# A change to a kernel

A Trainium2 kernel in raw Bass. Each change is traced through the code before it is run; then its result is given, and at the end why.

## The inputs

From the reference program:

~~~python
D_MODEL = 2048
BATCH = 1
SEQ = 256
DEPTH = 2
N_MIXERS = 2
HEAD_DIM = 128
N_QK_HEADS = D_MODEL // HEAD_DIM
N_V_HEADS = 2 * N_QK_HEADS
QK_DIM = N_QK_HEADS * HEAD_DIM
V_DIM = N_V_HEADS * HEAD_DIM
GDN_CONV_DIM = 2 * QK_DIM + V_DIM
GDN_PROJ_DIM = GDN_CONV_DIM + V_DIM + 4 * N_V_HEADS
SHORT_CONV_WIDTH = 5
CHUNK = 64
CONF_WIDTH = 31
FFN_HIDDEN = (8 * D_MODEL + 3 * 256 - 1) // (3 * 256) * 256
N_GDN_LAYERS = (DEPTH + 1) // 2
N_CONF_LAYERS = DEPTH // 2
RMS_EPS = 1e-6
LN_EPS = 1e-5
L2_EPS = 1e-6
kernel_name = "hybrid_gdn_conformer_encoder"
_drawn_inputs = setup_inputs
def setup_inputs(seed: int = 0) -> dict:
    key = jax.random.key(seed)
    ks = iter(jax.random.split(key, 32))
    f32 = jnp.float32
    nrm = lambda shape, s: jax.random.normal(next(ks), shape, f32) * s
    D = D_MODEL
    dt = jnp.exp(jax.random.uniform(next(ks), (N_GDN_LAYERS, 2, N_V_HEADS), f32,
                                    float(np.log(1e-3)), float(np.log(1e-1))))
    return {
        "x": nrm((BATCH, SEQ, D), 1.0),
        "c": nrm((BATCH, D), 1.0),
        "ada_w": nrm((DEPTH, D, 6 * D), 0.5 * D ** -0.5),
        "ada_b": nrm((DEPTH, 6 * D), 0.02),
        "norm_w": 1.0 + nrm((DEPTH, 4, D), 0.1),
        "gdn_in_w": nrm((N_GDN_LAYERS, D, GDN_PROJ_DIM), D ** -0.5),
        "gdn_conv_w": nrm((N_GDN_LAYERS, SHORT_CONV_WIDTH, GDN_CONV_DIM), SHORT_CONV_WIDTH ** -0.5),
        "gdn_A_log": jnp.log(jax.random.uniform(next(ks), (N_GDN_LAYERS, 2, N_V_HEADS), f32, 1.0, 16.0)),
        "gdn_dt_bias": dt + jnp.log(-jnp.expm1(-dt)),
        "gdn_norm_w": 1.0 + nrm((N_GDN_LAYERS, HEAD_DIM), 0.1),
        "gdn_out_w": nrm((N_GDN_LAYERS, V_DIM, D), V_DIM ** -0.5),
        "cf_pw1_w": nrm((N_CONF_LAYERS, D, 2 * D), D ** -0.5),
        "cf_pw1_b": nrm((N_CONF_LAYERS, 2 * D), 0.02),
        "cf_dw_w": nrm((N_CONF_LAYERS, CONF_WIDTH, D), CONF_WIDTH ** -0.5),
        "cf_dw_b": nrm((N_CONF_LAYERS, D), 0.02),
        "cf_ln_w": 1.0 + nrm((N_CONF_LAYERS, D), 0.1),
        "cf_ln_b": nrm((N_CONF_LAYERS, D), 0.02),
        "cf_pw2_w": nrm((N_CONF_LAYERS, D, D), D ** -0.5),
        "cf_pw2_b": nrm((N_CONF_LAYERS, D), 0.02),
        "ffn_in_w": nrm((DEPTH, D, 2 * FFN_HIDDEN), D ** -0.5),
        "ffn_out_w": nrm((DEPTH, FFN_HIDDEN, D), FFN_HIDDEN ** -0.5),
    }
def setup_inputs(seed=0):
    import zlib
    import numpy as np
    out = dict(_drawn_inputs(seed))
    spreads = {}
    factors = {'cf_pw1_b': 5.313, 'cf_dw_b': 3.037, 'cf_ln_b': 5.366, 'cf_pw2_b': 3.136}
    for name, (base, spread) in spreads.items():
        noise = np.random.default_rng([zlib.crc32(name.encode()), seed]).standard_normal(out[name].shape)
        drawn = base * np.exp(spread * noise) if base else spread * noise
        out[name] = __import__('jax').numpy.asarray(drawn.astype(out[name].dtype))
    for name, factor in factors.items():
        out[name] = (out[name] * factor).astype(out[name].dtype)
    return out
~~~

## The kernel

This version passes the check below. Parts that the changes do not touch are left out, as marked.

~~~python
import concourse.bass as bass
from concourse import mybir
from contextlib import ExitStack, contextmanager
P = 128
D = 2048
T = 256
TT = T // P
KC = D // P
NSL = 512
KT = 4
TILE = KT * NSL
HQ, HV = 16, 32
# ... lines 13 to 15 left out
NZ = VD // NSL
TAPS = 5
CTAPS = 31
TAPS_S = tuple(range(6)) + tuple(range(CTAPS - 6, CTAPS))
# ... lines 20 to 23 left out
NBLK = T // 32
RMS_EPS, LN_EPS, L2_EPS = 1e-6, 1e-5, 1e-6
class Tally:
    def __init__(self, sem, n=0):
        self.sem, self.n, self.off = sem, n, 0
    def inc(self, instruction):
        instruction.then_inc(self.sem, 1)
        self.n += 1
    def at(self):
        return self.n + self.off
    def wait(self, engine):
        engine.wait_ge(self.sem, self.at())
# ... lines 36 to 43 left out
def build(nc, x_in, c_in, ada_w, ada_b, norm_w, gdn_in_w, gdn_conv_w, gdn_A_log, gdn_dt_bias,
# ... lines 45 to 50 left out
    ds = bass.ds
    MUL, ADD, SUB, MIN = ALU.mult, ALU.add, ALU.subtract, ALU.min
    G_BA = 0
    G_QKV = 1
    G_Z = G_QKV + 4 * NQKV
    G_GO = G_Z + 4 * NZ
    G_F0 = G_GO + 8 * 4
# ... lines 58 to 67 left out
    stack = ExitStack()
    with stack:
        def sb(name, shape, dt=F32, at=stack):
            return at.enter_context(nc.sbuf_tensor(name, shape, dt))
        def sem(name):
            return stack.enter_context(nc.semaphore(name))
        def dram(name, shape):
            return nc.dram_tensor(name, shape, F32, kind="Internal").ap()
        d_qkn = dram("d_qkn", (2 * HQ, P, T))
# ... lines 77 to 84 stand in the diff
        wraw = sb("wraw", [P, 4, TILE])
        whi = sb("whi", [P, 2, TILE], F32R)
        wlo = sb("wlo", [P, 2, TILE], F32R)
        ident = sb("ident", [P, P])
        ones = sb("ones", [P, P])
        NV_NORM, NV_ADAB, NV_C, NV_CONV, NV_DW, NV_CF = 0, 128, 320, 336, 656, 1152
# ... lines 91 to 99 left out
        ada_st = ExitStack()
        aring = sb("aring", [P, 2, D], at=ada_st)
        aacc = sb("aacc", [P, 2, D], at=ada_st)
        p1 = ExitStack()
        p0 = ExitStack()
        aring0 = sb("aring0", [P, 4, D], at=p0)
        p0.close()
        h_hi = sb("h_hi", [P, KC, T], F32R, at=p1)
        h_lo = sb("h_lo", [P, KC, T], F32R, at=p1)
        hf = sb("hf", [P, 2, 4, T], at=p1)
        p1a = ExitStack()
# ... lines 111 to 114 left out
        cv = sb("cv", [P, 2, 4, T], at=p1)
        sv = sb("sv", [P, 4, T], at=p1)
        sq = sb("sq", [P, 4, T], at=p1)
        rn = sb("rn", [P, 4, T], at=p1)
        kn = sb("kn", [P, 4, T], at=p1)
        kst = sb("kst", [P, 4, T], at=p1)
        zw = sb("zw", [P, TT, NSL], at=p1)
        kks = sb("kks", [P, 4, TT, 32], at=p1)
        ba = sb("ba", [P, TT, P], at=p1)
# ... lines 124 to 169 stand in the diff
        yg = sb("yg", [P, TT, D], at=p2)
        cwb0 = sb("cwb0", [P, D], at=p2)
        dump0 = oT[:, 0:2, :].rearrange("p a t -> p (a t)")
        p2.close()
        p3 = ExitStack()
        aring3 = sb("aring3", [P, 2, D], at=p3)
        aacc3 = sb("aacc3", [P, 2, D], at=p3)
        h_hi3 = sb("h_hi3", [P, KC, T], F32R, at=p3)
        h_lo3 = sb("h_lo3", [P, KC, T], F32R, at=p3)
        hf3 = sb("hf3", [P, 2, 4, T], at=p3)
        y = sb("y", [P, TT, D], at=p3)
        cwb = sb("cwb", [P, D], at=p3)
        p3a = ExitStack()
        sg = sb("sg", [P, TT, NSL], at=p3a)
        gg = sb("gg", [P, TT, NSL], at=p3a)
        g_hi = sb("g_hi", [P, 4, T], F32R, at=p3a)
        g_lo = sb("g_lo", [P, 4, T], F32R, at=p3a)
        p3a.close()
        p4 = ExitStack()
        ev4 = sb("ev4", [P, 2, TT, NSL], at=p4)
        lnst = sb("lnst", [P, 2, T], at=p4)
        sg4 = sb("sg4", [P, 4, T], at=p4)
        glu = sb("glu", [P, 4, T], at=p4)
# ... lines 193 to 195 left out
        dwa = aacc3[:, 0, 0:4 * T].rearrange("p (b t) -> p b t", b=4)
        pw2b = ev4[:, :, :, :].rearrange("p a t n -> p (a t n)")
        dwo = y[:, :, :].rearrange("p a (k t) -> p (a k) t", t=T)
        psg = stack.enter_context(nc.psum_tensor("psg", [P, 2, TT, NSL], F32))
        pst = stack.enter_context(nc.psum_tensor("pst", [P, 4, T], F32))
        psn = stack.enter_context(nc.psum_tensor("psn", [P, 4, T], F32))
        ps_w = psg[:, 1, :, :].rearrange("p a (b m) -> p (a b) m", m=P)
# ... lines 203 to 258 left out
        cw_out = sem("cw_out")
        cw_land = sem("cw_land")
        gw_land = sem("gw_land")
        c_land = sem("c_land")
        c_init = sem("c_init")
# ... lines 264 to 272 stand in the diff
        ex_done = sem("ex_done")
        d0_done, d1_done = sem("d0_done"), sem("d1_done")
        la_done = sem("la_done")
        aq_done = sem("aq_done")
        lm_done = sem("lm_done")
        w_done, wt_done, t_done, t64_done = (sem(n) for n in ("w_done", "wt_done", "t_done", "t64_done"))
        rv_done = sem("rv_done")
        y_done, yc_done, h_done, s_done, u_done, uc_done = (sem(n) for n in ("y_done", "yc_done", "h_done", "s_done", "u_done", "uc_done"))
        x_done, r2_done = sem("x_done"), sem("r2_done")
        o_done, osq_done, oms_done, oln_done, ors_done, on_done, og_done, ot_done, oT_done = (
            sem(n) for n in ("o_done", "osq_done", "oms_done", "oln_done", "ors_done", "on_done", "og_done", "ot_done", "oT_done"))
        osp_hi, osp_lo = sem("osp_hi"), sem("osp_lo")
        g_tr, g_hi_ok, g_lo_ok, y_zero = (sem(n) for n in ("g_tr", "g_hi_ok", "g_lo_ok", "y_zero"))
        dwp_ok, dwa_ok = sem("dwp_ok"), sem("dwa_ok")
        t_a, t_g, sg_ok, glu_ok, dw_ok = (sem(n) for n in ("t_a", "t_g", "sg_ok", "glu_ok", "dw_ok"))
        ln_p, ln_v, ln_s = sem("ln_p"), sem("ln_v"), sem("ln_s")
# ... lines 289 to 318 stand in the diff
            return ap.rearrange("p (j n) -> p j n", n=NSL)
        gdn_in, gdn_out = gdn_in_w[0], gdn_out_w[0]
        pw1, pw2 = cf_pw1_w[0], cf_pw2_w[0]
        @block.sync
        def _(sp):
            def load_w(g, slot, src, dst=None):
                if not isinstance(g, int) or g >= 4:
                    sp.wait_ge(w_lo, g - 3)
                sp.dma_start(tile4(wraw[:, slot, :]) if dst is None else dst, src).then_inc(w_land[slot], 16)
            def load_ada(a, ring, flat, k):
# ... lines 329 to 331 left out
                if not isinstance(a, int) or a >= 2:
                    sp.wait_ge(a_used, a - 1)
                sp.dma_start(ring[:, slot, :], ada_w[layer][ds(k * P, P), ds(part * D, D)]).then_inc(a_land[slot], 16)
# ... lines 335 to 341 left out
            for r0, src in ((0, norm_w.rearrange("l n (k p) -> (l n k) p", p=P)),
# ... lines 343 to 345 left out
                sp.dma_start(stage[0:src.shape[0], r0, :], src).then_inc(vec_land, 16)
# ... lines 347 to 356 left out
            for src in (cf_pw1_b, cf_dw_b, cf_ln_w, cf_ln_b):
                s = src.rearrange("a (k p) -> (a k) p", p=P)
                sp.dma_start(stage[r0:r0 + s.shape[0], 11, :], s).then_inc(vec_land, 16)
                r0 += s.shape[0]
            for j in range(4):
                sp.dma_start(gwb[:, j, :], gdn_norm_w[0].partition_broadcast(P)).then_inc(gw_land, 16)
# ... lines 363 to 375 left out
            with sp.Fori(0, NQKV // 2 - 1) as i:
                for s in range(2):
                    load_qkv(2 * i + s + 2)
            for part, z0 in ((3, 0), (4, 4)):
                with sp.Fori(0, 2) as i:
# ... lines 381 to 385 left out
            load_w(G_GO, G_GO % 4, rows4(gdn_out, 0, 0))
            sp.wait_ge(w_used, G_GO)
# ... lines 388 to 394 left out
            sp.dma_start(ba2[:, :, :], d_ba.rearrange("t p n -> p t n")).then_inc(c_land, 16)
            sp.dma_start(alog[:, 0, :], gdn_A_log[0].rearrange("a b -> (a b)").partition_broadcast(P)).then_inc(c_land, 16)
            sp.dma_start(alog[:, 1, :], gdn_dt_bias[0].rearrange("a b -> (a b)").partition_broadcast(P)).then_inc(c_land, 16)
            sp.dma_start(skk[:, :, :].rearrange("p a b -> p (a b)"), d_kk.rearrange("p a b -> p (a b)")).then_inc(c_land, 16)
            sp.wait_ge(c_v, C_ROWS)
# ... lines 400 to 418 stand in the diff
            def load_z(h):
                sp.dma_start(zt[:, :, :, :].rearrange("p t a m -> p t (a m)"),
                             d_z[:, :, ds(2 * P * h, 2 * P)].rearrange("t p n -> p t n")).then_inc(z_land, 16)
# ... lines 422 to 429 stand in the diff
                    load_qk(h + 2)
                if nxt:
                    sp.wait_ge(rv_done, 4 * (h + 1))
                    load_v(h + 1)
                    sp.wait_ge(t64_done, h + 1)
                    load_inv(h + 1)
                if z:
                    if not isinstance(h, int) or h > 1:
                        sp.wait_ge(og_done, h - 1)
                    load_z(h - 1)
# ... lines 440 to 448 stand in the diff
                core_loads(h)
            core_loads(HQ - 2, r=False)
            core_loads(HQ - 1, nxt=False, r=False)
            core_loads(HQ, nxt=False, r=False)
            sp.wait_ge(oT_done, HQ)
            for j in range(1, 8):
                load_w(G_GO + j, (G_GO + j) % 4, rows4(gdn_out, j * KT * P, 0))
            with sp.Fori(1, 4) as n:
                for j in range(8):
                    load_w(G_GO + 8 * n + j, (G_GO + j) % 4, rows4(gdn_out, j * KT * P, n * NSL))
            def load_ffn(layer, g0):
# ... lines 460 to 468 left out
                with sp.Fori(0, (GRP - 1) // 2) as i:
# ... lines 470 to 497 left out
            sp.dma_start(pw2b, cf_pw2_b[0].partition_broadcast(P)).then_inc(pb_land, 16)
# ... lines 499 to 507 left out
        def _(pe):
            mm = nc.tensor.matmul
# ... lines 510 to 629 left out
            pe.wait_ge(c_init, C_POOL)
            pe.wait_ge(c_v, C_G)
# ... lines 632 to 638 left out
            pe.wait_ge(c_v, C_ROWT)
# ... lines 640 to 642 left out
            pe.wait_ge(c_v, C_ROWS)
            def step(h, par, M=True, A=True, B=True, C=True):
                b, q = h - 1, 1 - par
                def y_stage(o):
                    for c in range(4):
                        t = o if c < 2 else 1 - o
                        i = mm(ps_a[:, c, :], t64[:, q, c, t, :], rv[:, q, o, c, :], start=True, stop=True)
                    i.then_inc(y_done, 1)
                def h_stage(o):
                    pe.wait_ge(yc_done, 4 * b + 2 * o + 2)
                    for c in range(4):
                        t = o if c < 2 else 1 - o
                        i = mm(ps_b[:, c, :], dec[:, q, c, 0, 2 * t, :], yh[:, c, :], start=True, stop=True)
                    i.then_inc(h_done, 1)
                def u_stage(o):
                    pe.wait_ge(s_done, 4 * b + 2 * o + 2)
                    for c in range(4):
                        t = o if c < 2 else 1 - o
                        i = mm(ps_a[:, c, :], t64[:, q, c, t, :], rv[:, q, o, c, :], start=True, stop=True)
                    i.then_inc(u_done, 1)
                def kq(jt):
                    i = mm(psg[:, 0, jt, :], qk[:, 0, jt * P:(jt + 1) * P],
                           qk[:, :, :].rearrange("p k t -> p (k t)"), start=True, stop=True)
                    if jt:
                        i.then_inc(kq_done, 1)
                def w_stage(d):
# ... lines 669 to 681 stand in the diff
                    pe.wait_ge(t64_done, b + 1)
                    y_stage(0)
                if M:
                    pe.wait_ge(qk_land, 32 * (h + 2))
                    pe.wait_ge(mk_done, h + 1)
# ... lines 687 to 689 left out
                if M:
# ... lines 691 to 693 left out
                if A:
                    pe.wait_ge(inv_land, 128 * (h + 1))
                    w_stage(0)
                if B:
                    pe.wait_ge(uc_done, 2 * b + 1)
                    for c in range(4):
                        i = mm(ps_b[:, c, :], dec[:, q, c, 0, 1, :], uu[:, 0, c, :], start=True, stop=True)
                    i.then_inc(x_done, 1)
                if A:
# ... lines 703 to 706 left out
                if A:
# ... lines 708 to 712 left out
                if B:
# ... lines 714 to 717 left out
                    for t in range(TT):
                        for v in range(2):
                            terms = []
                            for d in range(2):
                                for o in range(2):
                                    tj = o if d == 0 else 1 - o
# ... lines 724 to 748 left out
            pe.wait_ge(oT_done, HQ)
# ... lines 750 to 841 left out
        def _(dve):
            tt, ts, stt = nc.vector.tensor_tensor, nc.vector.tensor_scalar, nc.vector.scalar_tensor_tensor
            def lo(g, j):
                dve.wait_ge(w_hi, g + 1)
                tt(wlo[:, j % 2, :], wraw[:, j % 4, :], whi[:, j % 2, :].bitcast(F32), SUB).then_inc(w_lo, 1)
            def ada(a, par, ring, acc, k, first=False):
                dve.wait_ge(a_land[par], 8 * (a - 2 * KC - par) + 16)
                c = cond[:, ds(k, 1)]
                if first:
                    ts(acc, ring[:, par, :], c, None, MUL).then_inc(a_used, 1)
                else:
                    dve.wait_ge(a_used, a)
                    stt(acc, ring[:, par, :], c, acc, MUL, ADD).then_inc(a_used, 1)
            def mod_add(n, flat):
                dve.wait_ge(a_fin, n)
                tt(mod[:, ds(flat, 1), :].rearrange("p a k -> p (a k)"), psn[:, 0, 0:KC],
                   vec[:, ds(NV_ADAB + flat * KC, KC)], ADD).then_inc(mod_ok, 1)
            def pre(n, xn, hi, lo_, hfb, mods, low0, weights=None):
                dve.wait_ge(mod_ok, mods)
                stt(aff[:, n, :], mod[:, 3 * n + 1, :], 1.0, vec[:, NV_NORM + 2 * n * KC:NV_NORM + (2 * n + 1) * KC],
                    ADD, MUL).then_inc(aff_ok, 1)
                for t in range(TT):
                    dve.wait_ge(sq_ok, TT * n + t + 1)
                    r = st[:, 2 * n, t:t + 1]
                    ts(r, r, 1.0 / D, RMS_EPS, MUL, ADD).then_inc(ms_ok, 1)
# ... lines 867 to 869 left out
                    ts(xn[:, t, :], x[:, t, :], r, None, MUL).then_inc(xn_ok, 1)
                dve.wait_ge(aff_ok, n + 1)
                def low(q):
                    dve.wait_ge((hf_v, hf_s)[q % 2], 2 * n + q // 2 + 1)
                    dve.wait_ge(pre_hi, 4 * n + q + 1)
                    tt(lo_[:, 4 * q:4 * q + 4, :], hfb[:, q % 2], hi[:, 4 * q:4 * q + 4, :].bitcast(F32),
                       SUB).then_inc(pre_lo, 1)
# ... lines 877 to 889 left out
            def post_col(n, j, yb, cw):
                dve.wait_ge(yq_ok, 8 * n + 2 * j + 2)
                yj = yb[:, :, j * NSL:(j + 1) * NSL]
                tt(yj, yj, cw[:, j * NSL:(j + 1) * NSL].unsqueeze(1).broadcast_to([P, TT, NSL]), MUL).then_inc(yc_ok, 1)
            def post(n, yb, cw):
                r = st[:, 2 * n + 1, :]
                dve.wait_ge(yq_ok, 8 * (n + 1))
                nc.vector.tensor_reduce(r, spart[:, :, :], axis=AX, op=ADD).then_inc(yr_ok, 1)
                dve.wait_ge(yr_ok, 3 * n + 1)
                ts(r, r, 1.0 / D, RMS_EPS, MUL, ADD).then_inc(yr_ok, 1)
# ... lines 900 to 904 left out
                for t in range(TT):
                    stt(x[:, t, :], yb[:, t, :], st[:, 2 * n + 1, t:t + 1], x[:, t, :], MUL, ADD).then_inc(x_up, 1)
            def cw_col(n, mods):
                dve.wait_ge(mod_ok, mods)
                stt(cwc[:, n, :], mod[:, 3 * n + 2, :], 1.0,
                    vec[:, NV_NORM + (2 * n + 1) * KC:NV_NORM + (2 * n + 2) * KC], ADD, MUL).then_inc(cwc_ok, 1)
# ... lines 911 to 920 left out
            for n in range(2):
                for k in range(KC):
# ... lines 923 to 926 left out
                    stt(aacc[:, n, :], aring0[:, a % 4, :], cond[:, k:k + 1], aacc[:, n, :], MUL, ADD).then_inc(a_used, 1)
# ... lines 928 to 1005 left out
            pr.inc(nc.vector.tensor_copy(bt[:, 0, :, 0:64], ba2[:, :, 0:64]))
            pr.inc(tt(bt[:, 0, :, 64:128], ba2[:, :, 64:128], alog[:, 1:2, :].broadcast_to([P, TT, 64]), ADD))
            pr.wait(dve)
            pr.inc(ts(bt[:, 0, :, 64:128], bt[:, 0, :, 64:128], -1.0, None, MUL))
            dve.wait_ge(c_s, 4)
            pr.wait(dve)
            flat = "p a b -> p (a b)"
            pr.inc(stt(bt[:, 2].rearrange(flat), bt[:, 0].rearrange(flat), 0.0, bt[:, 1].rearrange(flat), MIN, SUB))
            pr.wait(dve)
            pr.inc(tt(bt[:, 2, :, 64:128], bt[:, 2, :, 64:128], alog[:, 0:1, :].broadcast_to([P, TT, 64]), MUL))
            assert pr.n == C_G
# ... lines 1017 to 1019 left out
            dve.wait_ge(c_init, C_POOL)
            for t in range(TT):
                pr.inc(ts(dv(ncum[:, 0, t]), dvh(incl[:, t]), -1.0, None, MUL))
                pr.inc(nc.vector.tensor_copy(dv(ncum[:, 1, t]), dvh(cross[:, t])))
            for t in range(TT):
                r = rowsT[:, t, :].rearrange("p (d v k h) -> p d v k h", d=2, v=2, k=2)
                pr.inc(tt(r[:, :, :, 0, :], dvh(incl[:, t]), dvh(bt[:, 2, t, 0:64]), ADD))
                pr.inc(nc.vector.tensor_copy(r[:, :, :, 1, :], dvh(incl[:, t])))
            assert pr.n == C_ROWT
            dve.wait_ge(c_p, 2)
            pr.inc(nc.vector.tensor_copy(rows[:, :], psg[:, 0, 1, 0:T]))
            assert pr.n == C_ROWS
            dve.wait_ge(s_land, 16)
# ... lines 1033 to 1040 stand in the diff
            assert pr.n == C_SUB
            dve.wait_ge(c_s, 7)
            for c in range(4):
# ... lines 1044 to 1051 stand in the diff
            def step(h, par, M=True, A=True, B=True, C=True):
                b, p = h - 1, 1 - par
                def second_half(o):
                    dve.wait_ge(h_done, 2 * b + o + 1)
                    for d in range(2):
                        q = slice(64, P) if d == 0 else slice(0, 64)
                        tt(rv[q, p, o, 2 * d:2 * d + 2, :], ps_b[q, 2 * d:2 * d + 2, :], rv[q, p, o, 2 * d:2 * d + 2, :],
                           ADD).then_inc(s_done, 1)
                def mask(d):
                    tt(mkf[:, d, :, d * P:(d + 2) * P], kqf[:, d], mmf[:, d, :, d * P:(d + 2) * P], MUL)
                    n = 2 - 2 * d
                    return tt(mkf[:, d, :, n * P:(n + 1) * P], kqf[:, 1 - d, :, (1 - d) * P:(2 - d) * P],
                              mmf[:, d, :, n * P:(n + 1) * P], MUL)
                if A:
                    dve.wait_ge(d0_done, h + 1)
                    dve.wait_ge(mk_done, h + 1)
                    for c in range(4):
                        f = dec[:, par, c, 0].rearrange("p s m -> p (s m)")
                        i = tt(f, f, mk[:, c // 2, 0].rearrange("p s m -> p (s m)"), MUL)
# ... lines 1071 to 1074 left out
                if A:
                    dve.wait_ge(la_done, h + 1)
                    dve.wait_ge(w_done, 2 * h)
                    for d in range(2):
                        for v in range(2):
                            i = tt(lm[:, 2 * d + v, :, :], dec[:, par, 2 * d + v, 0, 0:3:2, :],
                                   m64[:, d:d + 1, :].broadcast_to([P, TT, P]), MUL)
                        i.then_inc(lm_done, 1)
                if M:
                    dve.wait_ge(kq_done, h + 2)
                    dve.wait_ge(aq_done, h + 1)
                    mask(0)
                if B:
                    dve.wait_ge(x_done, b + 1)
                    for d in range(2):
                        tt(rv[:, p, 1, 2 * d:2 * d + 2, :], ps_b[:, 2 * d:2 * d + 2, :], rv[:, p, 1, 2 * d:2 * d + 2, :],
                           ADD).then_inc(r2_done, 1)
                if M:
                    mask(1).then_inc(mk_done, 1)
                if C:
                    dve.wait_ge(osq_done, h - 1)
                    nc.vector.tensor_reduce(oms[:, 0, :], osq[:, :, :], axis=AX, op=ADD).then_inc(oms_done, 1)
                if B:
# ... lines 1098 to 1118 stand in the diff
                for s in range(2):
                    step(2 * i + s, s)
            step(HQ - 2, 0)
            step(HQ - 1, 1, M=False)
            step(HQ, 0, M=False, A=False)
            step(HQ + 1, 1, M=False, A=False, B=False)
            dve.wait_ge(oT_done, HQ)
            lo(G_GO, G_GO)
            lo(G_GO + 1, G_GO + 1)
            for q in range(8):
                dve.wait_ge(osp_hi, q + 1)
                tt(o_lo[:, 4 * q:4 * q + 4, :], oT[:, 4 * q:4 * q + 4, :], o_hi[:, 4 * q:4 * q + 4, :].bitcast(F32),
                   SUB).then_inc(osp_lo, 1)
            for j in range(2, 8):
                lo(G_GO + j, G_GO + j)
            dve.wait_ge(cw_land, 16)
            for n in range(1, 4):
                for j in range(8):
                    lo(G_GO + 8 * n + j, G_GO + j)
# ... lines 1138 to 1142 left out
            def ffn(f, g0, s0):
# ... lines 1144 to 1146 left out
                def mul(n, S, g_end):
# ... lines 1148 to 1151 left out
                    tt(gg[:, :, :], psg[:, (s0 + 1) % 2], sg[:, :, :], MUL).then_inc(ps_read, 1)
                def g_low(n):
                    dve.wait_ge(g_hi_ok, nm + n + 1)
                    tt(g_lo[:, :, :], pst[:, :, :], g_hi[:, :, :].bitcast(F32), SUB).then_inc(g_lo_ok, 1)
                def y_sum(S, g_end, par, j, n):
# ... lines 1157 to 1159 left out
                    tt(yj, psg[:, (s0 + par) % 2], yj, ADD).then_inc(ps_read, 1)
# ... lines 1161 to 1221 left out
            def dw(n, part):
# ... lines 1223 to 1236 left out
                if part and part[-1][0] == len(TAPS_V) - 1:
# ... lines 1238 to 1240 left out
                    tt(dst, dst, dwa, ADD).then_inc(dw_ok, 1)
# ... lines 1242 to 1257 left out
            lv.wait(dve)
# ... lines 1259 to 1266 left out
            lv.wait(dve)
# ... lines 1268 to 1272 left out
            for q in range(4):
                dve.wait_ge(ln_s, 5 + 2 * (q + 1))
                tt(h_lo3[:, 4 * q:4 * q + 4, :], hf3[:, q % 2], h_hi3[:, 4 * q:4 * q + 4, :].bitcast(F32),
                   SUB).then_inc(pre_lo, 1)
# ... lines 1277 to 1300 left out
        def _(act):
            av = nc.scalar.activation
            def hi(g, j):
# ... lines 1304 to 1306 left out
                av(whi[:, j % 2, :], wraw[:, j % 4, :], ACT.Copy).then_inc(w_hi, 1)
# ... lines 1308 to 1419 left out
            def kk_evac(z):
# ... lines 1421 to 1423 left out
                for q in range(4):
                    r = slice(32 * q, 32 * q + 32)
                    av(kks[r, :, :, :], blocks[r, :, :, r], ACT.Copy).then_inc(kk_ev, 1)
            with act.Fori(2, 4) as i:
# ... lines 1428 to 1433 left out
            act.wait_ge(c_v, 3)
            pr.inc(av(bt1, bt[:, 0].rearrange("p a b -> p (a b)"), ACT.Abs))
            pr.wait(act)
            pr.inc(av(bt1, bt1, ACT.Exp, scale=-1.0))
            pr.wait(act)
            pr.inc(av(bt1, bt1, ACT.Ln, bias=epsr[:, 2:3]))
            pr.inc(av(alog[:, 0, :], alog[:, 0, :], ACT.Exp))
            act.wait_ge(c_v, 4)
            for t in range(TT):
                pr.inc(av(beta[:, t].rearrange("p (d v) h -> p d v h", d=2),
                          bt[:, 2, t, 0:64].rearrange("p (d h v) -> p d v h", d=2, v=2), ACT.Exp))
            act.wait_ge(c_v, C_SUB)
# ... lines 1446 to 1452 stand in the diff
                    act.wait_ge(y_done, 2 * b + o + 1)
                    for d in range(2):
                        q = slice(0, 64) if d == 0 else slice(64, P)
                        av(yh[q, 2 * d:2 * d + 2, :], ps_a[q, 2 * d:2 * d + 2, :], ACT.Copy).then_inc(yc_done, 1)
                def solution(o):
                    act.wait_ge(u_done, 2 * b + o + 1)
                    av(uu[:, o, :, :], ps_a, ACT.Copy).then_inc(uc_done, 1)
                def decays(kind, done):
                    for c in range(4):
                        i = av(dec[:, 1 - par, c, kind].rearrange("p s m -> p (s m)"),
                               exb[:, c, kind].rearrange("p s m -> p (s m)"), ACT.Exp)
# ... lines 1464 to 1466 left out
                if C:
# ... lines 1468 to 1472 left out
                if A:
                    for d in range(2):
                        act.wait_ge(w_done, 2 * h + d + 1)
                        av(wt[:, 2 * d:2 * d + 2].rearrange("p c t m -> p (c t) m"), ps_w[:, 4 * d:4 * d + 4], ACT.Copy
# ... lines 1477 to 1479 left out
                if C:
# ... lines 1481 to 1487 left out
                if M:
                    act.wait_ge(ex_done, h + 2)
# ... lines 1490 to 1492 left out
                if C:
                    act.wait_ge(ot_done, h - 1)
                    av(oT[:, ds(2 * h - 4, 2), :], ps_oT, ACT.Copy).then_inc(oT_done, 1)
# ... lines 1496 to 1511 left out
            act.wait_ge(oT_done, HQ)
            for q in range(8):
                av(o_hi[:, 4 * q:4 * q + 4, :], oT[:, 4 * q:4 * q + 4, :], ACT.Copy).then_inc(osp_hi, 1)
            def y_evac(n):
                act.wait_ge(w_used, G_GO + 8 * n + 8)
# ... lines 1517 to 1649 left out
        def _(pool):
            ms, sel = nc.gpsimd.memset, nc.gpsimd.affine_select
            ms(stage[:, :, :], 0.0).then_inc(init, 1)
            ms(ones[:, :], 1.0).then_inc(init, 1)
            ms(ident[:, :], 0.0).then_inc(init, 1)
# ... lines 1655 to 1657 left out
            for n, e in enumerate((L2_EPS, RMS_EPS, 1.0)):
                ms(epsr[:, n:n + 1], e).then_inc(init, 1)
            pool.wait_ge(ps_read, 1)
            pool.dma_start(d_ba.rearrange("t p n -> p t n"), ba[:, :, :]).then_inc(ba_out, 16)
            with pool.Fori(0, 8) as s:
                pool.wait_ge(rn_done, s + 1)
                pool.wait_ge(kn_out, 16 * s)
                nc.gpsimd.tensor_tensor(kn[:, :, :], sv[:, :, :], rn[:, :, :], MUL).then_inc(kn_ready, 1)
                pool.wait_ge(kn_ready, s + 1)
                pool.dma_start(d_qkn[ds(4 * s, 4)].rearrange("b p t -> p b t"), kn[:, :, :]).then_inc(kn_out, 16)
# ... lines 1668 to 1671 left out
            def store_z(z, par):
# ... lines 1673 to 1679 left out
                pool.dma_start(d_z[:, :, ds(z * NSL, NSL)].rearrange("t p n -> p t n"), zw[:, :, :]).then_inc(z_out, 16)
# ... lines 1681 to 1688 left out
            with pool.Fori(2, 4) as i:
                for s in range(2):
                    z = 2 * i + s
                    pool.wait_ge(kk_done, z - 4)
                    pool.dma_start(kst[:, :, :], d_qkn[ds(HQ + 4 * z - 16, 4)].rearrange("b p t -> p b t")).then_inc(kst_land, 16)
# ... lines 1694 to 1699 left out
            def cw(n, dst, ready):
# ... lines 1701 to 1705 left out
                pool.dma_start(dst[:, :], d_cw[n].partition_broadcast(P)).then_inc(cw_land, 16)
            pr = Tally(c_init)
            pool.wait_ge(c_land, 64)
            for kind, value in ((0, -1.0), (1, float(P) ** -0.5)):
                pr.inc(ms(masks[:, :, kind], value))
            pr.wait(pool)
            for d in range(2):
                for kind in range(2):
                    for seg in (0, 2):
                        m, sign = masks[:, d, kind, seg, :], 1 - 2 * d
                        pr.inc(sel(out=m, in_=m, compare_op=ALU.is_gt if kind == 0 else ALU.is_ge, fill=0.0, base=0,
                                   pattern=[[sign, P]], channel_multiplier=-sign))
            pr.inc(ms(tri[:, :, :], 1.0))
            pr.wait(pool)
            for n, (sign, op) in enumerate(((1, ALU.is_ge), (-1, ALU.is_gt), (-1, ALU.is_ge), (1, ALU.is_gt))):
                pr.inc(sel(out=tri[:, n, :], in_=tri[:, n, :], compare_op=op, fill=0.0, base=0,
                           pattern=[[sign, P]], channel_multiplier=-sign))
            pr.inc(ms(m64[:, :, :], 0.0))
            pr.wait(pool)
            for d in range(2):
                for b in (0, 64):
# ... lines 1727 to 1743 stand in the diff
                    for c in range(4):
                        f = dec[:, par, c, 1].rearrange("p s m -> p (s m)")
                        i = nc.gpsimd.tensor_tensor(f, f, mk[:, c // 2, 1].rearrange("p s m -> p (s m)"), MUL)
                    i.then_inc(aq_done, 1)
                    pool.wait_ge(v_land, 16 * (h + 1))
                    if not isinstance(h, int) or h > 1:
                        pool.wait_ge(uc_done, 2 * h - 2)
                    for o in range(2):
                        for d in range(2):
                            t = o if d == 0 else 1 - o
# ... lines 1754 to 1771 stand in the diff
            with pool.Fori(0, 4) as n:
                steps = (len(TAPS_S) + 1) * n
                pool.wait_ge(dw_ok, n)
                pool.wait_ge(x_up, 4)
                nc.gpsimd.tensor_tensor(dwa, one, one, SUB).then_inc(dwa_ok, 1)
                for m, k in enumerate(TAPS_S):
                    off = k - CTAPS // 2
                    a, e = max(0, -off), T - max(0, off)
                    pool.wait_ge(dwp_ok, len(TAPS_S) * n + m + 1)
                    pool.wait_ge(dwa_ok, steps + m + 1)
                    nc.gpsimd.tensor_tensor(dwa[:, :, a:e], dwa[:, :, a:e], dwp[:, m % 4, :, a:e], ADD).then_inc(dwa_ok, 1)
# ... lines 1783 to 1787 left out
def kernel(**inputs):
# ... lines 1789 to 1793 left out
    for name in _INS:
        a = np.ascontiguousarray(inputs[name])
        arrays["in_" + name] = a
        args.append(nc.dram_tensor("in_" + name, a.shape, mybir.dt.from_np(a.dtype), kind="ExternalInput").ap())
    shape = tuple(inputs["x"].shape)
    args.append(nc.dram_tensor("out_x", shape, mybir.dt.float32, kind="ExternalOutput").ap())
# ... lines 1800 to 1802 left out
~~~

## The check

Each version is built for the chip and then run in the instruction-level simulator with its race detector on. The run must end, and the outputs must be finite and agree with the reference within bounds. A version can fail by a data race, a semaphore race, a deadlock, NaN or inf, wrong values, a read of memory that it has not written, or a refusal by the build. The simulator fills memory that was never written with NaN and refuses most reads of bytes that still belong to an earlier tile. The race detector takes semaphore waits and drains, with what follows from them, as order. Queue order serves between TensorE's matmuls and transposes, except in the row-tile case below; on another engine it does not order a compute instruction's write after an earlier compute instruction's read, whatever the distance. It also counts as data races, when nothing orders them, two engines on one PSUM bank and 32-partition quadrant, reads included; two matmuls from different row tiles of one tiling mode into one bank and quadrant; and two Pool instructions in which different Q7 cores both read or both write the same 16 partitions, the cores being counted from each operand's start partition. A wait on an engine's compute instruction covers its earlier compute instructions. Most reads of SBUF or PSUM bytes last written under another tensor's name are refused, padding included.

## Change 1, to the kernel above

~~~diff
--- before.py
+++ after.py
@@ -77,8 +77,9 @@
         d_v = dram("d_v", (TT, P, VD))
         d_z = dram("d_z", (TT, P, VD))
         d_rows = dram("d_rows", (8 * HQ, T))
+        d_rr = dram("d_rr", (HQ, 8, T))
         d_kk = dram("d_kk", (HQ * NBLK, 32, 32))
-        d_inv = dram("d_inv", (HQ * NBLK, 2, 4, 32, 32))
+        d_inv = dram("d_inv", (HQ * NBLK, 8, 32, 32))
         d_ba = dram("d_ba", (TT, P, P))
         d_cw = dram("d_cw", (4, D))
         x = sb("x", [P, TT, D])
@@ -124,46 +125,46 @@
         gwb = sb("gwb", [P, 4, P], at=p1)
         p1.close()
         ada_st.close()
-        p2 = ExitStack()
-        oT = sb("oT", [P, HV, T], at=p2)
-        p2a = ExitStack()
-        ncum = sb("ncum", [P, 2, TT, 4, HQ], at=p2a)
-        beta = sb("beta", [P, TT, 4, HQ], at=p2a)
-        masks = sb("masks", [P, 2, 2, 3, P], at=p2a)
-        m64 = sb("m64", [P, 2, P], at=p2a)
-        tri = sb("tri", [P, 4, P], at=p2a)
         epoch = ExitStack()
+        sinv = sb("sinv", [P, 8, 32, 32], at=epoch)
+        sdec = sb("sdec", [P, 4, 32, 32], at=epoch)
+        skk = sb("skk", [P, 32, 32], at=epoch)
+        tri = sb("tri", [P, 4, P], at=epoch)
         ba2 = sb("ba2", [P, TT, P], at=epoch)
         bt = sb("bt", [P, 3, TT, P], at=epoch)
         alog = sb("alog", [P, 2, 64], at=epoch)
         rowsT = sb("rowsT", [P, TT, P], at=epoch)
         rows = sb("rows", [P, T], at=epoch)
-        skk = sb("skk", [P, 32, 32], at=epoch)
         srow = sb("srow", [P, 8, 32], at=epoch)
-        sdec = sb("sdec", [P, 4, 32, 32], at=epoch)
-        stmp = sb("stmp", [P, 2, 2, 256], at=epoch)
-        sinv = sb("sinv", [P, 2, 4, 32, 32], at=epoch)
         epoch.close()
-        qk = sb("qk", [P, 2, T], at=p2a)
-        rr = sb("rr", [P, 8, T], at=p2a)
-        vt = sb("vt", [P, TT, 2, P], at=p2a)
+        stmp = skk[:, :, :].rearrange("p (c a) j -> p c (a j)", c=4)
+        p2 = ExitStack()
+        oT = sb("oT", [P, HV, T], at=p2)
+        p2a = ExitStack()
+        t64 = sb("t64", [P, 2, 4, TT, P], at=p2a)
+        lm = sb("lm", [P, 4, TT, P], at=p2a)
         zt = sb("zt", [P, TT, 2, P], at=p2a)
-        inv = sb("inv", [P, 2, 4, TT, P], at=p2a)
-        mk = sb("mk", [P, 2, 2, 3, P], at=p2a)
-        dec = sb("dec", [P, 2, 4, 2, 3, P], at=p2a)
-        lm = sb("lm", [P, 4, TT, P], at=p2a)
-        free_slot = wraw[:, (G_GO + 3) % 4, :].rearrange("p (a b c m) -> p a b c m", a=2, b=4, c=TT)
-        wt = free_slot[:, 0]
-        exb = wraw[:, (G_GO + 1) % 4:(G_GO + 1) % 4 + 2, :].rearrange("p a n -> p (a n)")[:, 0:24 * P].rearrange(
-            "p (c k s m) -> p c k s m", c=4, k=2, s=3)
-        assert (G_GO + 1) % 4 == 2 and (G_GO + 3) % 4 == 0
-        uu = free_slot[:, 1].rearrange("p b c m -> p (b c m)").rearrange("p (o c m) -> p o c m", o=2, c=4)
-        t64 = sb("t64", [P, 2, 4, TT, P], at=p2a)
-        rv = sb("rv", [P, 2, 2, 4, P], at=p2a)
-        yh = sb("yh", [P, 4, P], at=p2a)
         osq = sb("osq", [P, 4, P], at=p2a)
         og = sb("og", [P, 4, P], at=p2a)
         oms = sb("oms", [P, 3, 4], at=p2a)
+        rv = sb("rv", [P, 2, 2, 4, P], at=p2a)
+        sb("apart", [P, 896], at=p2a)
+        ncum = sb("ncum", [P, 2, TT, 4, HQ], at=p2a)
+        beta = sb("beta", [P, TT, 4, HQ], at=p2a)
+        masks = sb("masks", [P, 2, 2, 3, P], at=p2a)
+        m64 = sb("m64", [P, 2, P], at=p2a)
+        exb = sb("exb", [P, 4, 2, 3, P], at=p2a)
+        qk = sb("qk", [P, 2, T], at=p2a)
+        vt = sb("vt", [P, TT, 2, P], at=p2a)
+        yh = sb("yh", [P, 4, P], at=p2a)
+        mk = sb("mk", [P, 2, 2, 3, P], at=p2a)
+        dec = sb("dec", [P, 2, 4, 2, 3, P], at=p2a)
+        free_slot = wraw[:, (G_GO + 3) % 4, :].rearrange("p (a b c m) -> p a b c m", a=2, b=4, c=TT)
+        wt = free_slot[:, 0]
+        assert (G_GO + 1) % 4 == 2 and (G_GO + 3) % 4 == 0
+        uu = free_slot[:, 1].rearrange("p b c m -> p (b c m)").rearrange("p (o c m) -> p o c m", o=2, c=4)
+        rr = wraw[:, 2, :].rearrange("p (c t) -> p c t", t=T)
+        inv = wraw[:, 3, :].rearrange("p (s t m) -> p s t m", s=8, t=TT)
         p2a.close()
         o_hi = sb("o_hi", [P, HV, T], F32R, at=p2)
         o_lo = sb("o_lo", [P, HV, T], F32R, at=p2)
@@ -264,9 +265,9 @@
         c_v = sem("c_v")
         c_s = sem("c_s")
         c_p = sem("c_p")
-        rows_out = sem("rows_out")
+        rows_out, rr_out = sem("rows_out"), sem("rr_out")
         s_land = sem("s_land")
-        inv_out = sem("inv_out")
+        inv_out0, inv_out = sem("inv_out0"), sem("inv_out")
         qk_land, rr_land, v_land, z_land, inv_land = (sem(n) for n in ("qk_land", "rr_land", "v_land", "z_land", "inv_land"))
         kq_done = sem("kq_done")
         mk_done = sem("mk_done")
@@ -289,30 +290,26 @@
         pb_land = sem("pb_land")
         out_sem = sem("out_sem")
         C_G, C_ROWT, C_ROWS, C_SUB, C_DEC = 5, 13, 14, 17, 21
-        C_INV = C_DEC + 2 * (2 * 31 + 1)
+        C_INV = C_DEC + 2 * 31 + 2
         C_POOL = 22
-        C_POOL_INV = C_POOL + 2 * 31 + 1
         block = stack.enter_context(nc.Block())
-        def invert(engine, ops, count, parts):
-            for n in range(31):
-                steps = []
-                for d, v0, v1 in parts:
-                    j, a, b = (n, n + 1, 32) if d == 0 else (31 - n, 0, 31 - n)
-                    c0, c1 = (0, j + 1) if d == 0 else (j, 32)
-                    shape = [P, v1 - v0, b - a, c1 - c0]
-                    tmp = stmp[:, d, v0:v1, 0:(b - a) * (c1 - c0)].rearrange("p v (i c) -> p v i c", c=c1 - c0)
-                    steps.append((tmp, slice(2 * d + v0, 2 * d + v1), j, a, b, c0, c1, shape))
-                count.wait(engine)
-                for tmp, c, j, a, b, c0, c1, shape in steps:
-                    count.inc(ops.tensor_tensor(tmp, sdec[:, c, a:b, j].unsqueeze(3).broadcast_to(shape),
-                                                sinv[:, 0, c, j, c0:c1].unsqueeze(2).broadcast_to(shape), MUL))
-                count.wait(engine)
-                for tmp, c, j, a, b, c0, c1, shape in steps:
-                    to = sinv[:, 0, c, a:b, c0:c1]
-                    count.inc(ops.tensor_tensor(to, to, tmp, ADD))
-            count.wait(engine)
-            for _, c, *_ in steps:
-                count.inc(ops.tensor_copy(sinv[:, 1, c].rearrange("p c i j -> p c j i"), sinv[:, 0, c]))
+        def slot_of(a, c):
+            return 4 * a + (c + 2) % 4
+        def invert(count):
+            work = sinv[:, 2:6]
+            for j in range(31):
+                n, m = 31 - j, j + 1
+                shape = [P, 4, n, m]
+                tmp = stmp[:, :, 0:n * m].rearrange("p c (i k) -> p c i k", k=m)
+                to = work[:, :, m:32, 0:m]
+                count.wait(nc.vector)
+                count.inc(nc.vector.tensor_tensor(tmp, sdec[:, :, m:32, j].unsqueeze(3).broadcast_to(shape),
+                                                  work[:, :, j, 0:m].unsqueeze(2).broadcast_to(shape), MUL))
+                count.wait(nc.vector)
+                count.inc(nc.vector.tensor_tensor(to, to, tmp, ADD))
+            count.wait(nc.vector)
+            for to, of in ((6, 2), (0, 4)):
+                count.inc(nc.vector.tensor_copy(sinv[:, to:to + 2].rearrange("p c i j -> p c j i"), sinv[:, of:of + 2]))
         def rows4(w, r0, n0):
             return w[ds(r0, KT * P), ds(n0, NSL)].rearrange("(j p) n -> p j n", p=P)
         def tile4(ap):
@@ -400,19 +397,12 @@
             sp.dma_start(d_rows, rows[:, :]).then_inc(rows_out, 16)
             sp.wait_ge(rows_out, 16)
             sp.dma_start(srow[:, :, :], d_rows.rearrange("(c h) (b i) -> (h b) c i", h=HQ, i=32)).then_inc(s_land, 16)
-            sp.wait_ge(c_v, C_INV)
-            sp.wait_ge(c_init, C_POOL_INV)
-            sp.dma_start(d_inv.rearrange("p a c i j -> p (a c i j)"),
-                         sinv[:, :, :, :, :].rearrange("p a c i j -> p (a c i j)")).then_inc(inv_out, 16)
-            sp.wait_ge(inv_out, 16)
-            sp.wait_ge(c_init, C_POOL_INV + 1)
-            inv_view = d_inv.rearrange("(h t q) a c i j -> h t q i (a c) j", t=TT, q=4)
+            inv_view = d_inv.rearrange("(h t q) s i j -> h t q i s j", t=TT, q=4)
             def load_qk(h):
                 sp.dma_start(qk[:, 0, :], d_qkn[ds(HQ + h, 1)].rearrange("a p t -> p (a t)")).then_inc(qk_land, 16)
                 sp.dma_start(qk[:, 1, :], d_qkn[ds(h, 1)].rearrange("a p t -> p (a t)")).then_inc(qk_land, 16)
             def load_rr(h):
-                sp.dma_start(rr[:, :, :], d_rows.rearrange("(c h) t -> h c t", h=HQ)[ds(h, 1)].rearrange(
-                    "a c t -> (a c) t").partition_broadcast(P)).then_inc(rr_land, 16)
+                sp.dma_start(rr[:, :, :].rearrange('p c t -> p (c t)'), d_rr[ds(h, 1)].rearrange("a c t -> (a c t)").partition_broadcast(P)).then_inc(rr_land, 16)
             def load_v(h):
                 sp.dma_start(vt[:, :, :, :].rearrange("p t a m -> p t (a m)"),
                              d_v[:, :, ds(2 * P * h, 2 * P)].rearrange("t p n -> p t n")).then_inc(v_land, 16)
@@ -422,8 +412,8 @@
             def load_inv(h):
                 for t in range(TT):
                     for q in range(4):
-                        sp.dma_start(inv[32 * q:32 * q + 32, :, :, t, 32 * q:32 * q + 32].rearrange("p a c j -> p (a c) j"),
-                                     inv_view[ds(h, 1), t, q].rearrange("a i c j -> (a i) c j")).then_inc(inv_land, 16)
+                        sp.dma_start(inv[32 * q:32 * q + 32, :, t, 32 * q:32 * q + 32],
+                                     inv_view[ds(h, 1), t, q].rearrange("a i s j -> (a i) s j")).then_inc(inv_land, 16)
             def core_loads(h, nxt=True, z=True, r=True):
                 if r:
                     sp.wait_ge(kq_done, h + 2)
@@ -440,9 +430,24 @@
                 if r:
                     sp.wait_ge(ex_done, h + 2)
                     load_rr(h + 2)
+            for c in range(8):
+                sp.dma_start(d_rr[:, c, :], rows[HQ * c:HQ * (c + 1), :]).then_inc(rr_out, 16)
+            load_qk(0)
+            sp.wait_ge(rr_out, 16 * 8)
             load_rr(0)
-            load_qk(0)
-            core_loads(-1, z=False)
+            sp.wait_ge(kq_done, 1)
+            load_qk(1)
+            load_v(0)
+            sp.wait_ge(c_v, C_INV)
+            d_flat, s_flat = d_inv.rearrange("p s i j -> p (s i j)"), sinv[:, :, :, :].rearrange("p s i j -> p (s i j)")
+            sp.dma_start(d_flat[0:16], s_flat[0:16]).then_inc(inv_out0, 16)
+            sp.dma_start(d_flat[16:P], s_flat[16:P]).then_inc(inv_out, 16)
+            sp.wait_ge(c_init, C_POOL + 2)
+            sp.wait_ge(inv_out0, 16)
+            load_inv(0)
+            sp.wait_ge(ex_done, 1)
+            load_rr(1)
+            sp.wait_ge(inv_out, 16)
             core_loads(0, z=False)
             core_loads(1)
             with sp.Fori(2, HQ - 2) as h:
@@ -669,13 +674,13 @@
                     pe.wait_ge(lm_done, 2 * h + d + 1)
                     for c in (2 * d, 2 * d + 1):
                         for t in range(TT):
-                            i = mm(ps_w[:, 2 * c + t, :], lm[:, c, t, :], inv[:, 0, c, t, :], start=True, stop=True)
+                            i = mm(ps_w[:, 2 * c + t, :], lm[:, c, t, :], inv[:, slot_of(0, c), t, :], start=True, stop=True)
                     i.then_inc(w_done, 1)
                 def t_stage(d):
                     pe.wait_ge(wt_done, 2 * h + d + 1)
                     for c in (2 * d, 2 * d + 1):
                         for t in range(TT):
-                            i = mm(ps_w[:, 2 * c + t, :], wt[:, c, t, :], inv[:, 1, c, t, :], start=True, stop=True)
+                            i = mm(ps_w[:, 2 * c + t, :], wt[:, c, t, :], inv[:, slot_of(1, c), t, :], start=True, stop=True)
                     i.then_inc(t_done, 1)
                 if B:
                     pe.wait_ge(rv_done, 4 * (b + 1))
@@ -1033,8 +1038,8 @@
             sr4 = srow[:, :, :].rearrange("p (c k) i -> p c k i", k=2)
             for d in range(2):
                 pr.inc(tt(sdec[:, 2 * d:2 * d + 2],
-                          sr4[:, 2 * d:2 * d + 2, 0, :].unsqueeze(3).broadcast_to([P, 2, 32, 32]),
-                          sr4[:, 2 * d:2 * d + 2, 1, :].unsqueeze(2).broadcast_to([P, 2, 32, 32]), SUB))
+                          sr4[:, 2 * d:2 * d + 2, 0, :].unsqueeze(3 - d).broadcast_to([P, 2, 32, 32]),
+                          sr4[:, 2 * d:2 * d + 2, 1, :].unsqueeze(2 + d).broadcast_to([P, 2, 32, 32]), SUB))
             pr.wait(dve)
             sflat = sdec[:, :, :, :].rearrange("p c i j -> p (c i j)")
             pr.inc(ts(sflat, sflat, 0.0, None, MIN))
@@ -1044,8 +1049,6 @@
                 s1 = sdec[:, c].rearrange("p i j -> p (i j)")
                 pr.inc(stt(s1, skk[:, :, :].rearrange("p i j -> p (i j)"), -1.0, s1, MUL, MUL))
             assert pr.n == C_DEC
-            invert(dve, nc.vector, pr, ((0, 0, 2), (1, 0, 1)))
-            assert pr.n == C_INV
             mkf = mk[:, :, :, :, :].rearrange("p d k s m -> p d k (s m)")
             mmf = masks[:, :, :, :, :].rearrange("p d k s m -> p d k (s m)")
             kqf = psg[:, 0, :, :].rearrange("p t (k n) -> p t k n", k=2)
@@ -1098,21 +1101,19 @@
                     second_half(1)
                 if A:
                     dve.wait_ge(t_done, 2 * h + 2)
-                    tt(t64[:, par].rearrange("p c t m -> p (c t) m"), ps_w,
-                       inv[:, 1].rearrange("p c t m -> p (c t) m"), ADD).then_inc(t64_done, 1)
+                    for d in range(2):
+                        s = slot_of(1, 2 * d)
+                        i = tt(t64[:, par, 2 * d:2 * d + 2].rearrange("p c t m -> p (c t) m"), ps_w[:, 4 * d:4 * d + 4],
+                               inv[:, s:s + 2].rearrange("p c t m -> p (c t) m"), ADD)
+                    i.then_inc(t64_done, 1)
                 if C:
                     dve.wait_ge(ors_done, h - 1)
                     dve.wait_ge(ot_done, h - 2)
                     tt(og[:, :, :], ps_o, oms[:, 2, :].unsqueeze(2).broadcast_to([P, 4, P]), MUL).then_inc(on_done, 1)
-                if M:
-                    dve.wait_ge(rr_land, 16 * (h + 2))
-                    dve.wait_ge(d1_done, h + 1)
-                    for c in range(4):
-                        for seg, t, kind, tj in ((0, 0, 0, 0), (2, 1, 0, 1), (1, 1 - c // 2, 1, c // 2)):
-                            i = ts(exb[:, c, :, seg, :], rr[:, 2 * c:2 * c + 2, t * P:(t + 1) * P],
-                                   ncum[:, kind, tj, c, ds(h + 1, 1)], 0.0, ADD, MIN)
-                    i.then_inc(ex_done, 1)
             step(-1, 1, A=False, B=False, C=False)
+            invert(pr)
+            assert pr.n == C_INV
+            pr.wait(dve)
             step(0, 0, B=False, C=False)
             step(1, 1, C=False)
             with dve.Fori(1, HQ // 2 - 1) as i:
@@ -1446,7 +1447,7 @@
             sflat = sdec[:, :, :, :].rearrange("p c i j -> p (c i j)")
             pr.inc(av(sflat, sflat, ACT.Exp))
             assert pr.n == 7
-            act.wait_ge(c_init, C_POOL_INV + 2)
+            act.wait_ge(c_init, C_POOL + 2)
             def step(h, par, M=True, A=True, B=True, C=True):
                 b = h - 1
                 def first_half(o):
@@ -1727,17 +1728,13 @@
                     r = b + 32 * d
                     pr.inc(ms(m64[r:r + 32, d, b + 32 - 32 * d:b + 64 - 32 * d], 1.0))
                     pr.wait(pool)
-            pr.inc(ms(sinv[:, 0], 0.0))
+            pr.inc(ms(sinv[:, 2:6], 0.0))
             pr.wait(pool)
-            pr.inc(ms(sinv[:, 0].rearrange("p c i j -> p c (i j)")[:, :, 0:1024:33], 1.0))
+            pr.inc(ms(sinv[:, 2:6].rearrange("p c i j -> p c (i j)")[:, :, 0:1024:33], 1.0))
             assert pr.n == C_POOL
-            pool.wait_ge(c_v, C_DEC)
-            invert(pool, nc.gpsimd, pr, ((1, 1, 2),))
-            assert pr.n == C_POOL_INV
-            pool.wait_ge(inv_out, 16)
-            pr.inc(ms(inv[:, :, :, :, :], 0.0))
+            pr.inc(ms(inv[:, :, :, :], 0.0))
             pr.inc(ms(yh[:, :, :], 0.0))
-            def step(h, par, A=True, C=True):
+            def step(h, par, M=True, A=True, C=True):
                 if A:
                     pool.wait_ge(mk_done, h + 1)
                     pool.wait_ge(d1_done, h + 1)
@@ -1754,18 +1751,32 @@
                             nc.gpsimd.tensor_tensor(rv[:, par, o, 2 * d:2 * d + 2, :], vt[:, t, :, :],
                                                     beta[:, t, 2 * d:2 * d + 2, ds(h, 1)].broadcast_to([P, 2, P]),
                                                     MUL).then_inc(rv_done, 1)
+                if M:
+                    pool.wait_ge(rr_land, 16 * (h + 2))
+                    if h >= 0:
+                        pool.wait_ge(ex_done, h + 1)
+                        pool.wait_ge(d1_done, h + 1)
+                    for c in range(4):
+                        for seg, t, of, tj in ((0, 0, 0, 0), (2, 1, 0, 1), (1, 1 - c // 2, 1, c // 2)):
+                            i = nc.gpsimd.tensor_scalar(exb[:, c, :, seg, :], rr[:, 2 * c:2 * c + 2, t * P:(t + 1) * P],
+                                                        ncum[:, of, tj, c, h + 1:h + 2], 0.0, ADD, MIN)
+                    i.then_inc(ex_done, 1)
                 if C:
                     pool.wait_ge(on_done, h - 1)
                     pool.wait_ge(z_land, 16 * (h - 1))
                     nc.gpsimd.tensor_tensor(og[:, :, :], og[:, :, :], zt[:, :, :, :].rearrange("p t a m -> p (t a) m"),
                                             MUL).then_inc(og_done, 1)
+            pool.wait_ge(c_v, C_ROWT)
+            step(-1, 1, A=False, C=False)
+            pool.wait_ge(c_v, C_INV)
             step(0, 0, C=False)
             step(1, 1, C=False)
-            with pool.Fori(1, HQ // 2) as i:
-                for s in range(2):
-                    step(2 * i + s, s)
-            step(HQ, 0, A=False)
-            step(HQ + 1, 1, A=False)
+            for h in range(2, HQ - 2):
+                step(h, h % 2)
+            step(HQ - 2, 0)
+            step(HQ - 1, 1, M=False)
+            step(HQ, 0, M=False, A=False)
+            step(HQ + 1, 1, M=False, A=False)
             cw(0, cwb0, (oT_done, HQ))
             cw(1, cwb, (x_up, 2))
             one = ones[:, 0:1].unsqueeze(2).broadcast_to([P, 4, T])
~~~

### Trace

1. Hunks, in order.
 - DRAM: adds `d_rr`; `d_inv` becomes `(HQ*NBLK, 8, 32, 32)`.
 - SBUF: `epoch` now opens before `p2`. `stmp` becomes a view of `skk`, `rr` a view of `wraw` slot 2, `inv` of slot 3. `exb` becomes a tensor, and `apart` is padding.
 - Semaphores: adds `rr_out` and `inv_out0`.
 - Constants: `C_INV = C_DEC + 64`; `C_POOL_INV` goes. `invert` runs on Vector alone; `slot_of` is new.
 - SP: new start-up order, `load_rr` from `d_rr`, `load_inv` by slots.
 - PE: slot indices. DVE: transposed `sdec` for d=1, split `t64`, `exb` removed, `invert` after `step(-1)`.
 - ACT: waits `C_POOL + 2`. Pool: memsets, `exb`, unrolled steps.

2. Space, in KiB from the base of the closed `ada_st`. `epoch`: `sinv` 0–32, `sdec` 32–48, `skk` 48–52, `tri` 52–54, `ba2` 54–55, `bt` 55–58, `alog` to 58.5, `rowsT` to 59.5, `rows` to 60.5, `srow` to 61.5. Overlay: `oT` 0–32, `t64` 32–40, `lm` to 44, `zt` to 46, `osq` to 48, `og` to 50, `oms` 48 bytes, `rv` about 50–58, `apart` 3.5 more. `ncum` and everything later start just above 61.5, so they share no byte with `epoch`. `dec` ends near 118, below the old end of about 128.

3. Does each overlay write follow the last `epoch` access?
 - `t64` and `lm` are DVE writes after `invert(pr)` and `pr.wait(dve)`.
 - `rv` is a Pool write after `pool.wait_ge(c_v, C_INV)`. That covers `tri`, `ba2` and `bt`, since DVE had waited `c_p` 2 and `c_s` 7 by then.
 - `zt` is loaded by SP in `core_loads(1)`, after its `C_INV` wait.
 - `oT` is first written by ACT in step 2, on the output of head 0. ACT reaches it past PE step 1, which waits `inv_land` 256; the second group of eight loads is issued after `sp.wait_ge(inv_out, 16)`, so `sinv` has been read.
 - `rows` lies under `apart`, which nothing writes.

4. Is `wraw` free for `rr` and `inv`? The assert gives `G_GO % 4 == 1`, so slot 1 keeps the output weights and slot 0 holds `wt` and `uu`. SP has passed `sp.wait_ge(w_used, G_GO)`. Pool's memset of `inv` follows `pool.wait_ge(c_land, 64)`, whose DMAs are issued after that wait. Slots 2 and 3 are reloaded only after `oT_done` reaches HQ. All accesses carry the `wraw` name, so the foreign-name rule is met.

5. Inversion arithmetic. `slot_of(0,c)` for c=0..3 is 2,3,0,1; `slot_of(1,c)` is 6,7,4,5. Work slots 2..5 thus hold the inverse for c=0,1 and the transposed inverse for c=2,3. The d=1 `sdec` swaps its unsqueeze axes, so its upper matrix becomes lower, and the Gram block in `skk` is symmetric. The copies 6←2 and 0←4 fill the other forms. Trips: j=0 has n=31, m=1; j=15 has 16×16 = 256, exactly the `stmp` width; j=30 has n=1, m=31. Each product and add is preceded by `count.wait`. The count is 62+2, which equals `C_INV - C_DEC`. `skk` is last read at `C_DEC`, which the first wait covers. Values agree.

6. Memset counts: `C_POOL` stays 22, since the two `sinv` increments remain. `inv` and `yh` bring it to 24, matching `C_POOL + 2` at SP and ACT. PE and DVE still wait for 22.

7. DMA shapes. `d_rr[:, c, :]` takes 16 rows, partitions 16c to 16c+15, and `load_rr(0)` follows `rr_out` 128. The flat broadcast is 8·256 = 2048, one slot. Row p of `d_inv` is 8h+4t+q, so rows 0..15 cover heads 0 and 1, and `load_inv(0)` follows `inv_out0`. The later wait on `inv_out` precedes the other heads' loads. Destination and source are both [32, 8, 32].

8. Pool's new `exb`. All operands are in SBUF, so the Trainium skill's rule that GpSimd cannot touch PSUM is respected. `ncum` is ready at `C_ROWT`. First trip h=-1: waits `rr_land` 16, sets `ex_done` to 1. Trip h=0: waits 32 and `d1_done` 1, so ACT has read the old `exb`. Trip h=7: waits 144 and `d1_done` 8. Last trip h=14: waits 256 and sets 16. SP's last `load_rr` is head 15, issued after `ex_done` 15. Unrolled trips 2..13 plus 14 and 15 match the old loop.

9. Could the removed DVE block have carried an order that ACT needs? Its `ex_done` came after `second_half(1)`, which waits `h_done`, so it proved PE had finished the kind-0 `dec[:, q]` reads. Pool's `ex_done` does not. ACT then writes `dec[:, 1 - par]`, the same parity. PE reads kind 1 later still, in the output stage, and the old `ex_done` did not prove that; ACT must hold that order by its own waits. That stage consumes both solutions, so ACT's `solution(1)`, with its wait `u_done >= 2 * b + 2`, must lie before kind 1 is overwritten. Its exact place relative to kind 0 is in unprinted lines. Nothing printed shows a race, but this is a real residual risk.

10. `t64`: d=0 adds slots 6–7 to `ps_w[:, 0:4]`, d=1 adds 4–5 to `ps_w[:, 4:8]`, both after `t_done`. The increment on the second instruction covers the first, and `load_inv(h+1)` waits for it. `w_stage` and `t_stage` use the same mapping.

11. Deadlock. DVE `step(-1)` needs `kq_done` 1, hence only `load_qk(0)`, issued before SP waits for `C_INV`. ACT needs `c_init` 24, which no longer depends on the inversion. Pool `step(-1)` needs `rr_land` 16. In the steady state Pool M of step h needs `core_loads(h-1)`, whose waits are met by step h-1, including Pool's own C with `og_done` h-2. Pool M precedes C, and ACT's M needs Pool M. No cycle appears.

12. Old bytes under `sinv`: the memset of `sinv[:, 2:6]` falls on 8–24 KiB, formerly the second `aring` slot and the first `aacc` half. Before, the first to reuse those bytes was the late `oT`. The printed order is `c_land` after `w_used` at `G_GO`. Whether the last modulation accumulation and its column sum are also covered rests on the left-out SP lines just before the `ba2` load, so no failure follows from the print.

13. The waits, counts, slots and names that can be checked close. The riskiest new access is ACT's overwrite of `dec` under Pool's earlier `ex_done`; `act.wait_ge(u_done, 2 * b + o + 1)` closes it if it precedes the kind-0 write, as the output stage's needs suggest. The early reuse of the old modulation buffers comes next. A pass is the likelier forecast, and a data race is the likeliest failure.

Verdict before the run: it passes the check (chance of passing: 68 in 100).

### Result

The version passed the check. It also gave the right result on a Trainium2 chip.

## Why change 1 passed

A near version read memory that it had not written, or went out of bounds:

~~~text
RuntimeError: Attempt to read data for sbuf tensor ncum (id: 58) accessed memory that's potentially conflicting with
  - srow (line 71, 
~~~

From that version to this one:

~~~diff
--- before.py
+++ after.py
@@ -149,10 +149,9 @@
         oms = sb("oms", [P, 3, 4], at=p2a)
         rv = sb("rv", [P, 2, 2, 4, P], at=p2a)
-        sb("apart", [P, 850], at=p2a)
+        sb("apart", [P, 896], at=p2a)
         ncum = sb("ncum", [P, 2, TT, 4, HQ], at=p2a)
         beta = sb("beta", [P, TT, 4, HQ], at=p2a)
         masks = sb("masks", [P, 2, 2, 3, P], at=p2a)
         m64 = sb("m64", [P, 2, P], at=p2a)
-        nh = sb("nh", [P, 2, TT, 4], at=p2a)
         exb = sb("exb", [P, 4, 2, 3, P], at=p2a)
         qk = sb("qk", [P, 2, T], at=p2a)
@@ -273,5 +272,5 @@
         kq_done = sem("kq_done")
         mk_done = sem("mk_done")
-        ex_done, nh_done = sem("ex_done"), sem("nh_done")
+        ex_done = sem("ex_done")
         d0_done, d1_done = sem("d0_done"), sem("d1_done")
         la_done = sem("la_done")
@@ -1755,14 +1754,11 @@
                 if M:
                     pool.wait_ge(rr_land, 16 * (h + 2))
-                    if not isinstance(h, int) or h >= 0:
+                    if h >= 0:
                         pool.wait_ge(ex_done, h + 1)
                         pool.wait_ge(d1_done, h + 1)
-                    nc.gpsimd.tensor_copy(nh[:, :, :, :], ncum[:, :, :, :, ds(h + 1, 1)].rearrange(
-                        "p k t c a -> p k t (c a)")).then_inc(nh_done, 1)
-                    pool.wait_ge(nh_done, h + 2)
                     for c in range(4):
                         for seg, t, of, tj in ((0, 0, 0, 0), (2, 1, 0, 1), (1, 1 - c // 2, 1, c // 2)):
                             i = nc.gpsimd.tensor_scalar(exb[:, c, :, seg, :], rr[:, 2 * c:2 * c + 2, t * P:(t + 1) * P],
-                                                        nh[:, of, tj, c:c + 1], 0.0, ADD, MIN)
+                                                        ncum[:, of, tj, c, h + 1:h + 2], 0.0, ADD, MIN)
                     i.then_inc(ex_done, 1)
                 if C:
@@ -1776,7 +1772,6 @@
             step(0, 0, C=False)
             step(1, 1, C=False)
-            with pool.Fori(1, HQ // 2 - 1) as i:
-                for s in range(2):
-                    step(2 * i + s, s)
+            for h in range(2, HQ - 2):
+                step(h, h % 2)
             step(HQ - 2, 0)
             step(HQ - 1, 1, M=False)
~~~

The tightest place is where `ncum` begins. `epoch` and `p2` now start at the same base. `sinv` to `srow` take 32768 + 16384 + 4096 + 2048 + 1024 + 3072 + 512 + 3 × 1024 = 62976 bytes per partition, with `srow` as the last 1024. `oT` to `rv` take 59456 bytes. `sb("apart", [P, 896], at=p2a)` adds 3584, so `ncum` begins at 63040, 64 bytes past `srow`.

With 850 the near version had 3400 and `ncum` began at 62880, so its first 96 bytes (24 floats) lay in `srow`. The message names exactly this pair, a read of `ncum` conflicting with `srow`. That pins the `apart` line. The removed `nh` and the unrolled loop are not named.

`ncum` must be clear of `srow` because they live together. DVE writes `ncum` before `C_ROWT` (13). SP sends `rows` out after `c_v` reaches `C_ROWS` (14), then loads `srow`, which would land on values that Pool's `exb` instructions use for every head. `oT` to `rv` may overlap `epoch`, since their first writes come after its reads.

The rule is the checker's: most reads of bytes last written under another name are refused. On a chip the near version would likely compute with overwrite values in `ncum`; that was not run.

The trace in hindsight. Step 2 decided it: `ncum` "start just above 61.5" and shares no byte with `epoch`. In bytes that is 63040 against 62976, a margin of 64 that the step did not state.

False in step 2: "below the old end of about 128". The old `p2a` ended at 123440 bytes, about 120.5 KiB; the new `dec` end, 120896 bytes or about 118, is right.

Step 13 ranked the `dec` overwrite first and the old modulation buffers next, and did not name the `ncum` margin. Steps 9 and 13 rest on left-out ACT lines and a guess that `solution(1)` comes first; a wait for the solutions would not by itself show that the output stage's later reads had ended. Step 12 rests on left-out SP lines. The check found no fault on any of these in the run, but does not show which lines order them.

To carry over. When scratch buffers are laid under later tensors with a hand-sized pad, add both sides in bytes and check that each tensor live at the same time as the scratch starts past its last byte.
